# Two-layer network with mLSTM, HGRN, feed-forward and routed mixture of experts

A Trainium2 kernel in Tile, and a series of changes to it. Each change is traced through the code, then its result is given.

The kernel keeps 512 tokens with the 1024 features on partitions and streams weight blocks, which `Weights` splits into a high and a low F32R tile; `mm3` and `mm2` sum the partial products in PSUM tiles of tag "ps". Python generators for the heads are interleaved by `weave`, which fixes the program order from estimated engine times, while the framework adds the semaphores and hands out slots by tag. In `hgrn`, each head builds `A` from a diagonal and seven levels: `l2_` multiplies block halves on the Tensor engine and `l3` puts the masked products into `A`. In `experts`, `down` scales a 128-feature block for 152 rows, transposes it so that rows lie on partitions, and stores the rows in DRAM, save the second half of the last expert. `add` later gathers the rows in `Y` by index and adds them to `xt`.

## The inputs

The reference program's inputs, by name, type and shape:

~~~text
x: float32 [1, 512, 1024]
c: float32 [1, 1024]
ada_w: float32 [2, 1024, 6144]
ada_b: float32 [2, 6144]
norm1_w: float32 [2, 1024]
norm2_w: float32 [2, 1024]
final_norm_w: float32 [1024]
m_w_in: float32 [1, 1024, 3088]
m_i_bias: float32 [1, 8]
m_f_bias: float32 [1, 8]
m_conv_w: float32 [1, 4, 1024]
m_conv_b: float32 [1, 1024]
m_norm_w: float32 [1, 1024]
m_w_out: float32 [1, 1024, 1024]
h_w_in: float32 [1, 1024, 4096]
h_lb_logits: float32 [1, 1024]
h_norm_w: float32 [1, 1024]
h_w_out: float32 [1, 1024, 1024]
ffn_w_gate: float32 [1, 1024, 2816]
ffn_w_up: float32 [1, 1024, 2816]
ffn_w_down: float32 [1, 2816, 1024]
moe_router: float32 [1, 1024, 8]
moe_w_gate: float32 [1, 8, 1024, 1408]
moe_w_up: float32 [1, 8, 1024, 1408]
moe_w_down: float32 [1, 8, 1408, 1024]
~~~

## The kernel

This version passes the check below. Parts that the changes do not touch are left out, as marked.

~~~python
from contextlib import ExitStack
import numpy as np
import concourse.bacc as bacc
import concourse.bass as bass
import concourse.tile as tile
from concourse import mybir
from concourse.bass_utils import run_bass_kernel_spmd
F32 = mybir.dt.float32
F32R = mybir.dt.float32r
BF16 = mybir.dt.bfloat16
I32 = mybir.dt.int32
U32 = mybir.dt.uint32
AF = mybir.ActivationFunctionType
OP = mybir.AluOpType
AX = mybir.AxisListType
PSUM = bass.MemoryType.PSUM
DRAM = bass.MemoryType.DRAM
P = 128
D = 1024
T = 512
KT = D // P
NC = T // P
H = 8
DFF = 2816
FT = DFF // P
FE = 1408
ET = FE // P
NE = 8
EPS = 1e-6
RSQRT = (1595932665.0, (0.703952253, 1.68191391), (0.5, 1.5000003))
NEG = -1e30
F_FLOOR = 1e-30
H_ORDER = ("v0", "h2", "h4", "v1", "h6", "g0", "g4")
def _plan():
    plan, at = [], {}
    def add(name, blocks):
        at[name] = len(plan)
        plan.extend(blocks)
# ... lines 39 to 65 left out
PLAN, AT = _plan()
NB = len(PLAN)
MB = KT * 2 * ET + KT * ET
assert NB % 8 == 0 and MB % 8 == 0
VEC = {}
# ... lines 71 to 75 left out
NVEC = _n
CAP = 152
NSLOT = NE * CAP
NROW = NSLOT + 2 * T
NY = NSLOT - CAP
# ... lines 81 to 112 left out
CONST, CC = _consts()
EARLY = 3
# ... lines 115 to 131 left out
class Weights:
    def __init__(self, nc, raw, split, bufs, plan, ahead, loads):
        self.nc, self.raw, self.split, self.bufs, self.plan = nc, raw, split, bufs, plan
        self.ahead, self.loads, self.early = ahead, loads, {}
        self.freed, self.used, self.left = 0, None, []
        self.raws, self.slots, self.tasks = {}, {}, {}
        self.next_load = self.next_slot = self.loaded = self.now = 0
        self.n_slots = sum(c for _, _, c in plan)
    def load(self, n):
        while self.next_load < min(n, len(self.plan)):
            src, s0, cnt = self.plan[self.next_load]
            pool = self.early.get(self.next_load) or self.raw[self.next_load % len(self.raw)]
            t = pool.tile([P, 2, 1024], F32, name=f"raw{self.next_load}", tag="raw")
# ... lines 145 to 149 left out
    def want(self, slot):
        nc, left = self.nc, []
        while self.next_slot < min(slot + 1, self.n_slots, self.freed + self.bufs):
# ... lines 153 to 156 left out
            hi = self.split.tile([P, 1024], F32R, name=f"whi{s}", tag="whi")
            lo = self.split.tile([P, 1024], F32R, name=f"wlo{s}", tag="wlo")
# ... lines 159 to 162 left out
        return left
    def low(self, left):
        for lo, r, hi, i in left:
            self.nc.vector.tensor_sub(lo, r, hi.bitcast(F32))
            self.load(i + 1 + self.loads)
    def at(self, n, f):
        self.tasks.setdefault(self.now + n, []).append(f)
    def flush(self):
        while self.tasks:
            for f in self.tasks.pop(min(self.tasks)):
                f()
    def free(self):
        if self.used is not None:
            self.slots.pop(self.used, None)
            self.freed, self.used = self.used + 1, None
    def rush(self, n=8):
        self.free()
        for _ in range(n):
            self.low(self.left)
            self.left = self.want(self.next_slot)
        self.low(self.left)
        self.left = []
# ... lines 185 to 214 left out
class Plan:
    TABLES = {AF.Exp: ("exp_and_others", "natural_log_exp_and_others"), AF.Ln: ("natural_log", "natural_log_exp_and_others"),
              AF.Sigmoid: ("sigmoid",), AF.Silu: ("silu",), AF.Tanh: ("exp_and_others", "sigmoid", "silu")}
    def __init__(self):
        self.t = {"tensor": 0.0, "vector": 0.0, "scalar": 0.0}
        self.ready, self.end, self.table = {}, 0.0, None
# ... lines 221 to 244 left out
class Engine:
    def __init__(self, plan, name, engine):
        self._plan, self._name, self._engine = plan, name, engine
    def __getattr__(self, name):
        f, plan = getattr(self._engine, name), self._plan
        def g(*args, **kw):
            r = f(*args, **kw)
            plan.note(self._name, name, args, kw)
            return r
        return g
class Core:
    def __init__(self, nc):
        self._nc, self.plan = nc, Plan()
        for n in ("tensor", "vector", "scalar"):
            setattr(self, n, Engine(self.plan, n, getattr(nc, n)))
    def __getattr__(self, name):
        return getattr(self._nc, name)
def weave(plan, main, sides, lanes, slack, backlog):
    sides, live, t = list(sides), [], plan.t
    def fill():
        for x in list(sides):
            if len(live) < lanes and x[0]():
                sides.remove(x)
                live.append([t["tensor"], x[1], False])
    def step(x):
        plan.end = 0.0
        r = next(x[1], "end")
        if r == "end":
            live.remove(x)
        else:
            x[0], x[2] = max(plan.end, x[0]), r == "wait"
    def one():
        fill()
        for x in live:
            late = max(t["vector"], t["scalar"]) - t["tensor"]
            if not x[2] and x[0] <= t["tensor"] + slack and late < backlog:
                step(x)
                return True
        return False
    def force():
        fill()
        x = min(live, key=lambda x: (x[2], x[0]))
        step(x)
    for r in main:
        for x in live:
            x[2] = False
        if r == "wait":
            force()
        while one():
            pass
    fill()
    while live:
        for x in live:
            x[2] = False
        force()
        fill()
    assert not sides
class Kernel:
    def __init__(self, nc, tc, ctx, a, dbg):
        self.nc, self.tc, self.ctx, self.a, self.dbg = Core(nc), tc, ctx, a, dbg
        nc = self.nc
        pool = lambda name, bufs, **kw: ctx.enter_context(tc.tile_pool(name=name, bufs=bufs, **kw))
# ... lines 307 to 316 left out
    def ps(self, name, shape=(P, 512), dt=F32):
        return self.pp.tile(list(shape), dt, name=name, tag="ps")
    def slot(self, name, shape=(P, 512), dt=F32):
        return self.big.tile(list(shape), dt, name=name, tag="big")
    def C(self, name, g="c"):
        return self.cst[g][:, CC[g, name]]
    def consts(self, g, pool, **kw):
        src = self.a["const_" + g]
        self.cst[g] = pool.tile([P, src.shape[1]], F32, name=f"cst_{g}", **kw)
        self.nc.gpsimd.dma_start(self.cst[g], src)
    def V(self, name, i=None):
        s = VEC[name]
        return self.vec[:, s] if i is None else self.vec[:, s.start + i:s.start + i + 1]
    def rsqrt(self, v, pool, name):
        V = self.nc.vector
        y, a = (pool.tile(list(v.shape), F32, name=f"{name}{i}", tag=f"{name}{i}") for i in "ya")
# ... lines 333 to 338 left out
    def table(self, name):
        plan = self.nc.plan
        if plan.table != name:
            self.nc._nc.scalar.preload_act_table_set(name)
            plan.table = name
            plan.t["scalar"] += 1.28
    def dump(self, name, tiles):
        if name in self.dbg:
            o = self.dbg[name]
            n = 0
            for t in tiles:
                if t.dtype == F32R:
                    t = t.bitcast(F32)
                w = 1
                for s in t.shape[1:]:
                    w *= s
                src = t if len(t.shape) == 2 else t.rearrange("p a b -> p (a b)")
                self.nc.sync.dma_start(o[0:t.shape[0], n:n + w], src)
                n += w
    def mm3(self, acc, w, x, start, stop):
        mm = self.nc.tensor.matmul
        mm(acc, w[0], x[0], start=start, stop=False)
        mm(acc, w[0], x[1], start=False, stop=False)
        mm(acc, w[1], x[0], start=False, stop=stop)
    def mm2(self, acc, w, x, start, stop):
        mm = self.nc.tensor.matmul
        mm(acc, w[0], x, start=start, stop=False)
        mm(acc[:, 0], w[1], x[:, 0], start=False, stop=stop)
    def setup(self):
        nc, a = self.nc, self.a
        c = self.const
        self.cond = self.adp.tile([P, D], F32, name="cond")
        nc.sync.dma_start(self.cond, self.a["c"].to_broadcast([P, D]))
        self.vec = c.tile([P, NVEC], F32, name="vec")
        nc.gpsimd.dma_start(self.vec, a["vec"])
        self.x = []
        for k in range(KT):
            t = self.xp.tile([P, T], F32, name=f"x{k}", tag="x")
# ... lines 377 to 380 left out
        self.one = c.tile([P, 1], F32, name="one")
        nc.vector.memset(self.one, 1.0)
        self.eps = c.tile([P, 1], F32, name="eps")
        nc.vector.memset(self.eps, EPS)
        self.mean = c.tile([P, P], F32, name="mean")
        nc.vector.memset(self.mean, 1.0 / D)
        self.mod = [c.tile([P, 6, 8], F32, name=f"mod{l}") for l in range(2)]
        self.A = [c.tile([P, 2, 8], F32, name=f"A{l}") for l in range(2)]
    def scale_of(self, l, i, s=slice(0, 8)):
        self.nc.vector.scalar_tensor_tensor(self.A[l][:, i, s], self.mod[l][:, 3 * i + 1, s], 1.0,
                                            self.V(f"n{i + 1}_{l}")[:, s], op0=OP.add, op1=OP.mult)
    def times_c(self, out, t):
        self.nc.vector.scalar_tensor_tensor(t, t, 1.0, self.cond, op0=OP.mult, op1=OP.mult, accum_out=out)
    def bias(self, l, j):
        return self.V(f"ab{l}").rearrange("p (j d) -> p j d", j=6)[:, j]
    def ada_first(self, pool):
        nc = self.nc
        raws = {}
        AB, S = nc.scalar.activation, self.mod[0]
        b = pool.tile([P, KT], F32, name="ab", bufs=1)
        n1 = self.V("n1_0")
        nc.vector.scalar_tensor_tensor(b, self.bias(0, 1), 1.0, n1, op0=OP.add, op1=OP.mult)
        def load(d):
            if d < KT:
                raws[d] = pool.tile([P, 2, D], F32, name=f"ad{d}", tag="ad")
                nc.sync.dma_start(raws[d], self.a["ada0"][d])
# ... lines 407 to 419 left out
    def ada_rest(self):
# ... lines 421 to 425 left out
        def load():
            for i in left if self.ada_room else ():
                pool = self.ada_room.pop(0)
                raws.append((pool.tile([P, D], F32, name=f"ar{i}", tag="ar", bufs=2), pool))
# ... lines 430 to 445 left out
    def ada(self, n=1):
        for _ in range(n):
            next(self.ada_g, None)
    def square(self, k):
# ... lines 450 to 452 left out
        sq = self.nrm.tile([P, T], F32, name="sq", tag="tmp" if k else "ssq", **({} if k else {"bufs": 1}))
# ... lines 454 to 460 left out
    def token_scale(self):
# ... lines 462 to 468 left out
        v = self.nrm.tile([P, NC], F32, name="ms", tag="ms", bufs=1)
        self.nc.vector.tensor_scalar(v, ps, EPS, None, op0=OP.add)
        self.rs = self.rsqrt(v, self.nrm, "rs")
    def norm(self, l, i, before=()):
# ... lines 473 to 476 left out
        rs = self.nrm.tile([P, T], F32, name="rs", tag="rs", bufs=1)
# ... lines 478 to 482 left out
        def s0(k):
            u[k] = self.nrm.tile([P, T], F32, name="u", tag="tmp")
            nc.vector.scalar_tensor_tensor(u[k], self.x[k], sc[:, k:k + 1], rs, op0=OP.mult, op1=OP.mult)
            his[k] = self.act.tile([P, T], F32R, name=f"hi{k}", tag="act")
            nc.scalar.activation(his[k], u[k], AF.Identity, bias=sh[:, k:k + 1])
        def s1(k):
            lo = self.act.tile([P, T], F32R, name=f"lo{k}", tag="act")
            nc.vector.scalar_tensor_tensor(lo, u[k], sh[:, k:k + 1], his[k].bitcast(F32), op0=OP.add, op1=OP.subtract)
            self.hn.append((his[k], lo))
# ... lines 492 to 500 left out
    def resid(self, k, ps, l, j):
        self.nc.vector.scalar_tensor_tensor(self.x[k], ps, self.mod[l][:, j, k:k + 1], self.x[k],
                                            op0=OP.mult, op1=OP.add)
# ... lines 504 to 513 left out
    def tile_ws(self, b, xs, acc):
        n = len(xs)
        for k in range(n):
            self.mm3(acc, self.W.get(b + k), xs[k], k == 0, k == n - 1)
            if k % 2:
                yield
    def tile_tok(self, b, i, acc):
        mm = self.nc.tensor.matmul
        ts = slice(i * P, (i + 1) * P)
        for k in range(KT):
# ... lines 524 to 528 left out
            if k % 2:
                yield
    def out_proj(self, name, hh, l, side=lambda: None):
        b = AT[name]
        xs, accs = [], {}
        def mm(k, f):
            nonlocal b
            self.mm3(accs[f], self.W.get(b), xs[k], k == 0, k == KT - 1)
            b += 1
        def done(f):
            self.resid(f, accs.pop(f), l, 2)
            self.square(f)
# ... lines 541 to 563 left out
    def to_dmajor(self, tp, w, pool, name):
        tag = "act" if pool is self.act else "big"
        hi = pool.tile([P, T], F32R, name=f"yhi{name}", tag=tag)
        lo = pool.tile([P, T], F32R, name=f"ylo{name}", tag=tag)
        self.nc.scalar.activation(hi, tp, AF.Copy, scale=w)
        self.nc.vector.scalar_tensor_tensor(lo, tp, w, hi.bitcast(F32), op0=OP.mult, op1=OP.subtract)
        return hi, lo
    def mlstm(self):
        nc, tc = self.nc, self.tc
        V, S = nc.vector, nc.scalar
        ident = self.C("ident")
        with ExitStack() as ctx:
            one = ctx.enter_context(tc.tile_pool(name="one", bufs=1))
            self.consts("m", one)
            ident_b = one.tile([P, P], BF16, name="ident_b")
            neg_b = one.tile([P, P], BF16, name="neg_b")
            selw = one.tile([P, 4, P], F32, name="selw")
            R = one.tile([P, T], F32, name="R")
            nc.gpsimd.memset(R, 0.0)
            with tc.tile_pool(name="adf", bufs=6) as adf, tc.tile_pool(name="rawf", bufs=2) as rawf:
                self.W.early = {2: rawf, 3: rawf}
                a0 = self.ada_first(adf)
                S.activation(self.cond, self.cond, AF.Silu)
                for k in range(KT):
                    self.square(k)
                self.W.rush(2)
                accs = self.group_first("m_g0", 7, self.norm(0, 0, (a0,)))
            self.dump("hn0", [x for h in self.hn for x in h])
            self.big = ctx.enter_context(tc.tile_pool(name="big0", bufs=24))
            va_p = ctx.enter_context(tc.tile_pool(name="va", bufs=8))
            sm = ctx.enter_context(tc.tile_pool(name="sm", bufs=4))
            V.tensor_copy(ident_b, ident)
            V.tensor_copy(neg_b, self.C("neg", "m"))
            V.tensor_copy(selw[32:40].rearrange("p q (s d) -> p (q s) d", s=2),
                          ident[32:40, 32:40].unsqueeze(2).to_broadcast([8, 8, 64]))
            qk = {}
            def conv(f, ps):
                y = qk[f] = self.slot(f"qk{f}")
                cw = lambda j: self.V("cw", j * 8 + f)
                S.activation(y, ps, AF.Identity, scale=cw(3), bias=self.V("cb", f))
                for j in (1, 2, 3):
                    V.scalar_tensor_tensor(y[:, j:], ps[:, :T - j], cw(3 - j), y[:, j:], op0=OP.mult, op1=OP.add)
            def silu(f):
                S.activation(qk[f], qk[f], AF.Silu)
            g = accs[0]
            gb = self.V("gb")
            s8 = lambda name: self.slot(name)[0:8]
            ib = sm.tile([8, 1], F32, name="ib", tag="ib")
            th, li, z, az, lf, m, bc, w = (s8(n) for n in ("th", "li", "z", "az", "lf", "m", "bc", "w"))
            V.tensor_scalar(ib, gb[0:8], 1.0 / 15.0, None, op0=OP.mult)
            V.tensor_scalar(z, g[32:40], gb[32:40], None, op0=OP.add)
            S.activation(th, g[0:8], AF.Tanh, bias=ib, scale=1.0 / 15.0)
            self.W.rush()
            conv(0, accs[1])
            S.activation(az, z, AF.Abs)
            S.activation(az, az, AF.Exp, scale=-1.0)
# ... lines 620 to 626 left out
            V.tensor_copy(w[:, 0:P], R[0:8, 0:P])
            ch = lambda t: t.rearrange("p (c t) -> p c t", t=P)
            V.tensor_tensor(ch(w[:, P:]), ch(R[0:8, P:]),
                            m[:, P - 1:T - P:P].unsqueeze(2).to_broadcast([8, NC - 1, P]), op=OP.add)
# ... lines 631 to 633 left out
            cols = one.tile([P, NC, P], F32, name="cols")
            for f in (0, 4):
                silu(f)
            va, ys, og, hh, rsd = {}, {}, {}, {}, {}
            def rows():
                cp = self.ps("cp")
                for c in range(NC):
                    nc.tensor.transpose(cp[:, c * P:(c + 1) * P], R[:, c * P:(c + 1) * P], ident)
                V.tensor_copy(cols, cp.rearrange("p (c r) -> p c r", c=NC))
            todo = [(1, accs[3]), (5, accs[4]), (2, accs[5]), (6, accs[6])]
            def convs():
                for n in range(3):
                    fs = [todo.pop(0) for _ in range(2)]
                    for f, ps in fs:
                        conv(f, ps)
                        yield
                    for f, _ in fs:
                        silu(f)
                    yield
            def main():
                for n, f in enumerate((3, 7)):
                    acc = self.ps(f"qk{f}")
                    yield from self.tile_ws(AT["m_qk"] + 8 * n, self.hn, acc)
                    todo.append((f, acc))
                    self.ada()
                for a in range(2):
                    for i in range(NC):
                        acc = self.ps(f"v{a}{i}")
                        yield from self.tile_tok(AT["m_v"] + 32 * a, i, acc)
                        if a == i == 0:
                            rows()
                        t = va_p.tile([P, 4, P + 1], F32, name=f"va{a}{i}", tag="va")
                        S.activation(t[:, :, 0:P], acc.rearrange("p (h d) -> p h d", h=4), AF.Copy)
                        nc.gpsimd.memset(t[:, :, P:P + 1], 1.0)
                        va[a, i] = t
                        self.ada()
                for a in range(2):
                    for i in range(NC):
                        acc = self.ps(f"o{a}{i}")
                        yield from self.tile_tok(AT["m_o"] + 32 * a, i, acc)
                        t = og[a, i] = self.slot(f"og{a}{i}")
                        V.tensor_copy(t, acc)
                        self.ada(2)
                    for i in range(NC):
                        S.activation(og[a, i], og[a, i], AF.Sigmoid)
            def pair(p):
# ... lines 680 to 718 left out
                dec = sm.tile([P, NC], F32, name=f"dec{p}", tag="dec")
# ... lines 720 to 725 left out
                dn = sm.tile([P, NC, 2], F32, name=f"dn{p}", tag="dn")
                ssq = sm.tile([P, NC, 2], F32, name=f"ssqm{p}", tag="ssqm")
                def n0(c):
                    cs = slice(c * P, (c + 1) * P)
                    nu = nus[c] = self.ps(f"nu{p}{c}", (P, 2, P + 1))
                    if c < NC - 1:
                        cu = self.ps(f"cu{p}{c}", (P, P + 1))
                        new = st[c + 1] = sm.tile([P, 2, P + 1], F32, name=f"st{p}{c}", tag="st")
# ... lines 734 to 737 left out
                    for s in range(2):
                        nc.tensor.matmul(nu[:, s, :], PT[s][:, cs], va[a, c][:, hl + s, :],
                                         start=s == 0 or c == 0, stop=c == 0)
                    if c:
                        nc.tensor.matmul(nu, q[:, cs], st[c], start=False, stop=True)
                    if c < NC - 1:
                        for s in range(2):
                            hs = slice(64 * s, 64 * s + 64)
                            if c == 0:
                                V.tensor_copy(new[hs, s], cu[hs])
# ... lines 748 to 750 left out
                def n1(c):
                    nu = nus.pop(c)
                    if (a, c) not in ys:
                        ys[a, c] = self.slot(f"y{a}{c}")
                    y = ys[a, c][:, hl * P:(hl + 2) * P].rearrange("p (s d) -> p s d", s=2)
                    S.activation(y, nu[:, :, 0:P], AF.Copy)
                    V.scalar_tensor_tensor(dn[:, c], nu[:, :, P], -1.0, cols[:, c, 96 + 2 * p:98 + 2 * p],
                                           op0=OP.mult, op1=OP.max)
                    V.tensor_tensor(dn[:, c], dn[:, c], nu[:, :, P], op=OP.max)
                    sq = sm.tile([P, P], F32, name="sqm", tag="sqm", bufs=2)
# ... lines 761 to 769 left out
            def close(h):
                a, hl = h // 4, slice((h % 4) * P, (h % 4 + 1) * P)
                for c in range(NC):
                    y = ys[a, c][:, hl]
                    V.scalar_tensor_tensor(y, y, rsd[h][:, c:c + 1], og[a, c][:, hl], op0=OP.mult, op1=OP.mult)
                yield
                tp = self.ps(f"tph{h}")
                for c in range(NC):
                    nc.tensor.transpose(tp[:, c * P:(c + 1) * P], ys[a, c][:, hl], ident)
                yield
                hh[h] = self.to_dmajor(tp, self.V("mnw", h), self.big if h < 4 else self.act, f"h{h}")
            sides = [(lambda: True, convs())]
            sides += [(lambda p=p: 4 + p in qk and (0, 0) in va, pair(p)) for p in range(4)]
            sides += [(lambda h=h: (h // 4, NC - 1) in og and h in rsd, close(h)) for h in range(4)]
            self.W.ahead = 4
            weave(nc.plan, main(), sides, 2, 0.0, 3.0)
            self.W.ahead = 3
            self.dump("y", [ys[a, c] for a in range(2) for c in range(NC)])
            def heads():
                todo = [close(h) for h in range(4, H)]
                for h in range(4):
                    for t in todo:
                        next(t, None)
                    yield hh[h]
                for h in range(4, H):
                    yield hh[h]
# ... lines 796 to 798 left out
    def ffn(self):
        nc, tc = self.nc, self.tc
        with ExitStack() as ctx:
            self.big = ctx.enter_context(tc.tile_pool(name="big1", bufs=30))
            self.ada_room += [ctx.enter_context(tc.tile_pool(name="adx", bufs=2))] * 2
# ... lines 804 to 811 left out
            def tile(b, xs, name):
                acc = self.ps(name)
                for _ in self.tile_ws(b, xs, acc):
                    pass
                return acc
# ... lines 817 to 839 left out
    def hgrn(self):
        nc, tc = self.nc, self.tc
        V, S = nc.vector, nc.scalar
        ident = self.C("ident")
        with ExitStack() as ctx:
            pool = lambda name, bufs: ctx.enter_context(tc.tile_pool(name=name, bufs=bufs))
            big, one, sm = pool("big2", 2), pool("one2", 1), pool("sm2", 4)
            new = lambda name, tag, bufs, shape=(P, 512): big.tile(list(shape), F32, name=name, tag=tag, bufs=bufs)
            self.consts("h", one)
            rm = self.C("rm", "h")
            lvm = one.tile([P, 7, 64], U32, name="lvm")
            self.consts("l", self.nrm, tag="tmp")
            V.tensor_copy(lvm, self.C("lv", "l").rearrange("p (l t) -> p l t", l=7))
            e = one.tile([P, 3, 8], F32, name="lbs")
# ... lines 854 to 890 left out
            def proj():
# ... lines 892 to 895 left out
                z = self.nrm.tile([P, T], F32, name="zero", tag="tmp")
# ... lines 897 to 935 left out
            def sel(qk, h):
                return bass.AP(tensor=qk.tensor, offset=qk.offset,
                               ap=[list(qk.ap[0]), [2 * h, T // (2 * h)], [h + T, 2], [1, h]])
            def core(h):
# ... lines 940 to 946 left out
                eb = sm.tile([P, NC], F32, name="eb", tag="eb")
# ... lines 948 to 951 left out
                for c in range(NC - 1):
                    cs = slice(c * P, (c + 1) * P)
                    S.activation(kl[:, cs], bc[:, cs], AF.Exp, scale=-1.0, bias=bc[:, (c + 1) * P - 1:(c + 1) * P])
                A = new("A", "A", 3)
                V.tensor_tensor(A.rearrange("p (c t) -> p c t", c=NC), ad.rearrange("p (c t) -> p c t", c=NC),
                                ident.unsqueeze(1).to_broadcast([P, NC, P]), op=OP.mult)
                yield
                n3 = (NC - 1) * P
# ... lines 960 to 963 left out
                for c in range(NC - 1):
                    nc.tensor.transpose(kp[:, c * P:(c + 1) * P], kl[:, c * P:(c + 1) * P], ident)
                kt = kl
                levels = ((6, 1), (5, 2), (4, 4), (3, 8), (2, 16), (1, 32), (0, 64))
                Es, Ms, Ls = {}, {}, {}
                def split(t, n):
                    return t.rearrange("p (b s j) -> p b s j", s=2, j=n)
                def l0(i):
# ... lines 972 to 976 left out
                    E = Es[i] = self.nrm.tile([P, T], F32, name=f"E{n}", tag="tmp")
                    b4, e4 = split(bc, n), split(E, n)
                    mid = b4[:, :, 0, n - 1:n].to_broadcast([P, T // (2 * n), n])
                    V.tensor_tensor(e4[:, :, 1], b4[:, :, 1], mid, op=OP.subtract)
                    V.tensor_tensor(e4[:, :, 0], mid, b4[:, :, 0], op=OP.subtract)
                    S.activation(E, E, AF.Exp)
                def l1_(i):
                    n = levels[i][1]
                    if n > 1:
                        M = Ms[i] = new(f"M{n}", "M", 3)
                        V.tensor_tensor(split(M, n), split(Es.pop(i), n), sel(qk, n), op=OP.mult)
                def l2_(i):
                    n = levels[i][1]
                    if n > 1:
                        left = Ms.pop(i)
                        right = split(left, n)[:, :, 1]
                    else:
                        left, right = qk[:, 0], q1.rearrange("p (b j) -> p b j", j=1)
                    lp = Ls[i] = self.ps(f"al{n}{h}", (P, 256))
                    bn = P // (2 * n)
                    for c in range(NC):
                        nc.tensor.matmul(lp[:, c * 64:(c + 1) * 64], left[:, c * P:(c + 1) * P],
                                         right[:, c * bn:(c + 1) * bn], start=True, stop=True)
                def l3(i):
                    li, n = levels[i]
                    bn = P // (2 * n)
                    msk = lvm[:, li].rearrange("p (b j) -> p b j", j=n).unsqueeze(1).to_broadcast([P, NC, bn, n])
                    V.copy_predicated(split(A, n)[:, :, 1].rearrange("p (c b) j -> p c b j", c=NC), msk,
                                      Ls.pop(i).rearrange("p (c b j) -> p c b j", c=NC, j=n))
                for _ in skew(len(levels), l0, l1_, l2_, l3, back=True):
                    yield
# ... lines 1008 to 1011 left out
                for c in range(NC):
                    cs = slice(c * P, (c + 1) * P)
                    vc = v[a, c][:, hc]
                    if c < NC - 1:
                        su = self.ps(f"su{h}{c}", (P, P))
                        nc.tensor.matmul(su, kt[:, cs], vc, start=True, stop=True)
                    nc.tensor.matmul(op[:, cs], A[:, cs], vc, start=True, stop=c == 0)
                    if c:
                        nc.tensor.matmul(op[:, cs], qi[:, cs], St, start=False, stop=True)
                    if c < NC - 1:
                        n = sm.tile([P, P], F32, name="St", tag="St")
# ... lines 1023 to 1028 left out
                ssq = sm.tile([P, NC], F32, name="ssqh", tag="ssqh")
                y = qi
                for c in range(NC):
                    cs = slice(c * P, (c + 1) * P)
                    S.activation(y[:, cs], op[:, cs], AF.Square, accum_out=ssq[:, c:c + 1])
                V.tensor_scalar(ssq, ssq, 1.0 / P, EPS, op0=OP.mult, op1=OP.add)
                yield
                rs = self.rsqrt(ssq, sm, "rsh")
                for c in range(NC):
                    cs = slice(c * P, (c + 1) * P)
                    S.activation(y[:, cs], op[:, cs], AF.Copy, scale=rs[:, c:c + 1])
                done.add(h)
                yield
                tp = self.ps(f"tph{h}")
                for c in range(NC):
                    nc.tensor.transpose(tp[:, c * P:(c + 1) * P], y[:, c * P:(c + 1) * P], ident)
                yield
                t = hh[h] = self.xp.tile([P, T], F32, name=f"hh{h}", tag="x")
# ... lines 1047 to 1050 left out
            def heads():
                for h in range(H):
                    while h not in hh or h not in on:
                        yield None
                    hi = self.act.tile([P, T], F32R, name=f"hhi{h}", tag="act")
                    lo = self.act.tile([P, T], F32R, name=f"hlo{h}", tag="act")
                    S.activation(hi, hh[h], AF.Copy)
                    V.tensor_sub(lo, hh[h], hi.bitcast(F32))
                    self.x[h] = self.xp.tile([P, T], F32, name=f"xr{h}", tag="x")
                    nc.gpsimd.dma_start(self.x[h], self.X[h])
                    yield hi, lo
            out = self.out_proj("h_out", heads(), 1, lambda: next(self.side, None))
            def main():
                yield from proj()
                for _ in range(H - 2):
                    while next(out) == "wait":
                        yield "wait"
                    yield
            done, on = {-2, -1}, set()
            weave(nc.plan, main(), [(lambda h=h: h in LF, core(h)) for h in range(H)], 3, 0.0, 3.0)
            return out
    def router(self):
        nc, V = self.nc, self.nc.vector
        bps = self.ps("bps", (P, NE))
        for k in range(KT):
            nc.tensor.matmul(bps, self.mod[1][:, 3, k:k + 1].to_broadcast([P, P]), self.rw[:, k], start=k == 0, stop=k == KT - 1)
        V.tensor_tensor(self.rwa, self.rw, self.A[1][:, 1].unsqueeze(2).to_broadcast([P, KT, NE]), op=OP.mult)
        V.tensor_copy(self.rwb, bps)
    def pre_route(self, pool, lps, xt):
        nc = self.nc
        ident = self.C("ident")
        tp = {}
        lgt = self.ps("lgt")
        def logits(k):
# ... lines 1085 to 1088 left out
            for i in range(NC):
                ts = slice(i * P, (i + 1) * P)
                mm(lps[:, i], self.lgs[:, ts], ident[:NE, :NE], start=i == 0, stop=False)
            for i in range(NC):
                ts = slice(i * P, (i + 1) * P)
                mm(lps[:, i], self.x[k][:, ts], self.rwa[:, k], start=False, stop=i == NC - 1)
            next(scale, None)
        def turn(k, i):
            if (i, k // 4) not in tp:
                tp[i, k // 4] = self.ps(f"xt{i}{k // 4}")
            nc.tensor.transpose(tp[i, k // 4][:, (k % 4) * P:(k % 4 + 1) * P], self.x[k][:, i * P:(i + 1) * P], ident)
        def evac(i, j):
            xt[i][j] = self.act.tile([P, 512], F32, name=f"xt{i}{j}", tag="act")
            if i % 2 or j:
                nc.scalar.activation(xt[i][j], tp.pop((i, j)), AF.Copy)
            else:
                nc.vector.tensor_copy(xt[i][j], tp.pop((i, j)))
        for i in range(NC):
            for k in range(4):
# ... lines 1108 to 1113 left out
        for k in range(4, KT):
# ... lines 1115 to 1117 left out
            if k == KT - 2:
                self.lgs = pool.tile([NE, T], F32, name="lgs")
# ... lines 1120 to 1128 left out
        for i in range(NC):
            for j in range(2):
                zt[i][j] = self.act.tile([P, 512], F32, name=f"zt{i}{j}", tag="act")
                nc.scalar.activation(zt[i][j], xt[i][j], AF.Copy, scale=self.rs[:, i:i + 1])
        self.zt = zt
    def route(self, pool, lps, xt):
        nc, tc = self.nc, self.tc
        V, S = nc.vector, nc.scalar
        n3 = [P, NC, NE]
        t = lambda name, dt=F32, shape=n3: pool.tile(list(shape), dt, name=name)
# ... lines 1139 to 1168 left out
        def picks(e, i, w):
            t = self.nrm.tile([P, T], F32, name=f"pick{e}{i}", tag=("tmp", "rs")[i == 3], **({"bufs": 1} if i == 3 else {}))[:, :CAP]
            V.tensor_scalar(t, self.C("row", "r"), rank[:, i, e:e + 1], w, op0=OP.is_equal, op1=OP.mult)
            return t
# ... lines 1173 to 1246 left out
    def moe(self, out, stop):
        nc, tc = self.nc, self.tc
        V, S = nc.vector, nc.scalar
        with ExitStack() as ctx:
            pool = lambda name, bufs: ctx.enter_context(tc.tile_pool(name=name, bufs=bufs))
            rp = pool("rp", 1)
            self.consts("r", rp)
            self.fw = rp.tile([P, 2, 512], F32, name="fw")
            nc.gpsimd.dma_start(self.fw.rearrange("p j c -> p (j c)"), self.a["fnw"].to_broadcast([P, D]))
            self.sel = [rp.tile([n, T], F32R, name=f"sel{n}") for n in (P, CAP - P)]
            self.bef = rp.tile([P, P], BF16, name="bef")
            nc.gpsimd.tensor_copy(self.bef, self.C("before", "r"))
            self.one_b = rp.tile([P, P], BF16, name="one_b")
# ... lines 1260 to 1271 left out
            with ExitStack() as ctx:
                pools = [ctx.enter_context(tc.tile_pool(name=n, bufs=2)) for n in ("xe", "he", "wk", "rawm")]
# ... lines 1274 to 1280 left out
    def overflow(self, xt):
        nc, tc = self.nc, self.tc
        V, S = nc.vector, nc.scalar
# ... lines 1284 to 1286 left out
        with tc.tile_pool(name="ov", bufs=1) as op:
            hn = [op.tile([P, T], F32, name=f"ohn{k}") for k in range(KT)]
# ... lines 1289 to 1293 left out
            with tc.For_i(0, NE, 1) as e:
                gm = op.tile([P, NC], F32, name="ogm")
                nc.sync.dma_start(gm, self.GM[bass.ds(e, 1)].rearrange("e p i -> p (e i)"))
                hs = []
                for f in range(ET):
                    w = op.tile([P, 2, KT, P], F32, name=f"ow{f}", tag="ow")
# ... lines 1300 to 1305 left out
                    h = op.tile([P, T], F32, name=f"oh{f}")
# ... lines 1307 to 1309 left out
                for d in range(KT):
                    if d % 4 == 0:
                        s0 = d * ET // KT
                        w = op.tile([P, 6, KT * P], F32, name=f"owd{d}", tag="owd")
# ... lines 1314 to 1319 left out
                    y = op.tile([P, T], F32, name=f"oy{d}", tag="oy")
# ... lines 1321 to 1327 left out
    def experts(self, xp, hp, wk, xt, pick, rest):
        nc, W = self.nc, self.W
        V, S = nc.vector, nc.scalar
# ... lines 1331 to 1333 left out
        def fetch(e):
            rows[e] = [[self.xp.tile([P, T], F32, name=f"xr{q}{j}{e}", tag="x")[:n] for j in range(2)]
# ... lines 1336 to 1340 left out
        def place(e):
            xs[e] = xp.tile([P, KT, 2, CAP], F32R, name=f"x{e}", tag="x")
        def turn(e, k0, kn):
            tp = self.ps(f"xT{e}{k0}", (P, kn, CAP))
            for k in range(kn):
                kk = k0 + k
                cs = slice((kk % 4) * P, (kk % 4 + 1) * P)
                if e == 0:
                    for i in range(NC):
                        nc.tensor.matmul(tp[:, k], xt[i][kk // 4][:, cs], pick[i], start=k + i == 0, stop=k + i == kn + NC - 2)
                else:
                    xr = rows[e]
                    nc.tensor.transpose(tp[:, k, 0:P], xr[0][kk // 4][:, cs], ident)
                    nc.tensor.transpose(tp[:, k, P:CAP], xr[1][kk // 4][:, cs], ident[:R2, :R2])
            hi, lo = xs[e][:, k0:k0 + kn, 0], xs[e][:, k0:k0 + kn, 1]
            t = None
            def t0():
                nonlocal t
                t = wk.tile([P, 3, CAP], F32, name=f"xm{e}{k0}", tag="xm", bufs=1)[:, :kn]
                for k in range(kn):
                    S.activation(t[:, k], tp[:, k], AF.Identity, scale=self.A[1][:, 1, k0 + k:k0 + k + 1],
                                 bias=self.mod[1][:, 3, k0 + k:k0 + k + 1])
            def t1():
                S.activation(hi, t, AF.Copy)
            def t2():
                V.tensor_sub(lo, t, hi.bitcast(F32))
# ... lines 1367 to 1370 left out
        def act(e, f, gu):
            t = hp.tile([P, 2, CAP], F32, name=f"t{e}{f}", tag="t", bufs=4)
            h = hs[e, f] = hp.tile([P, 2, CAP], F32R, name=f"h{e}{f}", tag="h", bufs=ET + EARLY + 2)
            def a0():
                for u in range(2):
                    S.activation(t[:, u], gu[u][:, 1], AF.Copy)
            def a1():
                for u in range(2):
                    V.tensor_add(t[:, u], t[:, u], gu[u][:, 0])
            def a2():
                S.activation(t[:, 0], t[:, 0], AF.Silu)
            def a3():
                V.tensor_mul(t[:, 0], t[:, 0], t[:, 1])
                S.activation(h[:, 0], t[:, 0], AF.Copy)
            def a4():
                V.tensor_sub(h[:, 1], t[:, 0], h[:, 0].bitcast(F32))
            for i, g in enumerate((a0, a1, a2, a3, a4)):
                W.at(i + 1, g)
        def down(e, d, yp):
            y = wk.tile([P, CAP], F32, name=f"y{e}{d}", tag="y", bufs=4)
            g2 = self.mod[1][:, 5, d:d + 1]
            j, cs = d // 4, slice((d % 4) * P, (d % 4 + 1) * P)
            if d % 4 == 0:
                ys[e, j] = [self.ps(f"yp{e}{j}"), self.ps(f"yq{e}{j}", (R2, 512))]
            if d == 0:
                ys[e] = [wk.tile([P, 2, 512], F32, name=f"yt0{e}", tag="yt0", bufs=1),
                         wk.tile([R2, 2, 512], F32, name=f"yt1{e}", tag="yt1", bufs=1)]
            tp, yt = ys[e, j], ys[e]
            def b0():
                S.activation(y, yp[:, 1], AF.Copy, scale=g2)
            def b1():
                V.scalar_tensor_tensor(y, yp[:, 0], g2, y, op0=OP.mult, op1=OP.add)
            def b2():
                nc.tensor.transpose(tp[0][:, cs], y[:, 0:P], ident)
                nc.tensor.transpose(tp[1][:, cs], y[:, P:CAP], ident)
            def b3():
                if (e, j) == (NE - 1, 1):
                    for q, n in enumerate((P, R2)):
                        hi, lo = (self.xp.tile([P, T], F32R, name=f"ly{x}{q}", tag="x")[:n] for x in "hl")
                        S.activation(hi, tp[q], AF.Copy)
                        V.tensor_sub(lo, tp[q], hi.bitcast(F32))
                        self.last_y += [(q, hi), (q, lo)]
                    return
                for q in range(2):
                    S.activation(yt[q][:, j], tp[q], AF.Copy)
                to, r0 = (self.YL, 0) if e == NE - 1 else (self.Y[j], e * CAP)
                nc.gpsimd.dma_start(to[r0:r0 + P], yt[0][:, j])
                nc.gpsimd.dma_start(to[r0 + P:r0 + CAP], yt[1][:, j])
            for i, g in enumerate((b0, b1, b2) + ((b3,) if d % 4 == 3 else ())):
                W.at(i + 1, g)
        self.last_y = []
        def select():
            tp = [self.ps(f"st{n}", (n, T)) for n in (P, R2)]
            for i in range(NC):
                t = self.last_rows(i)
                nc.tensor.transpose(tp[0][:, i * P:(i + 1) * P], t[:, 0:P], ident)
                nc.tensor.transpose(tp[1][:, i * P:(i + 1) * P], t[:, P:CAP], ident)
            for q in range(2):
                S.activation(self.sel[q], tp[q], AF.Copy)
        parts = ((0, 3), (3, 3), (6, 2))
        place(0)
        for p in parts:
            turn(0, *p)
        def add(i, j):
            for c in range(2):
                y = self.xp.tile([P, T], F32, name=f"yg{i}{j}{c}", tag="x")
                nc.gpsimd.indirect_dma_start(out=y, out_offset=None, in_=self.Y[j],
                                             in_offset=bass.IndirectOffsetOnAxis(ap=r["else"][:, c, i:i + 1], axis=0))
                W.at(3 + c, lambda y=y, c=c: V.scalar_tensor_tensor(xt[i][j], y, g["else"][:, c, i:i + 1], xt[i][j],
                                                                    op0=OP.mult, op1=OP.add))
        b = AT["moe"]
        adds = ((3, 5, 6, 8, 9, 10), (1, 2))
        for kind, e, i in moe_steps():
            if kind == "g":
                gu = []
                for u in range(2):
                    gu.append(self.ps(f"gu{e}{i}{u}", (P, 2, CAP)))
                    for k in range(KT):
                        self.mm2(gu[u], W.get(b), xs[e][:, k], k == 0, k == KT - 1)
# ... lines 1450 to 1453 left out
                if e + 1 < NE:
# ... lines 1455 to 1458 left out
                    if i in (7, 8, 9):
                        turn(e + 1, *parts[i - 7])
                elif i in adds[0]:
                    add(adds[0].index(i) % 4, adds[0].index(i) // 4)
                if (e, i) == (NE - 2, 5):
# ... lines 1464 to 1477 left out
    def finish(self, rp, xt, g, r):
        nc, tc = self.nc, self.tc
        V, S = nc.vector, nc.scalar
        with tc.tile_pool(name="fin", bufs=4) as fp:
            ssq = fp.tile([P, 2, NC], F32, name="zs", bufs=1)
            rs = fp.tile([P, NC], F32, name="zr", bufs=1)
            o = [fp.tile([P, 2, 512], F32, name=f"o{i}", tag="o") for i in range(NC)]
            ys = [self.xp.tile([P, T], F32, name=f"yl{i}", tag="x") for i in range(NC)]
# ... lines 1486 to 1506 left out
    def run(self, stop=None):
        tc, nc = self.tc, self.nc
        self.XG = [self.dram.tile([NROW, 512], F32, name=f"XG{j}") for j in range(2)]
        self.Y = [self.dram.tile([NY, 512], F32, name=f"Y{j}") for j in range(2)]
        self.YL = self.dram.tile([CAP, 512], F32, name="YL")
        self.X = self.dram.tile([KT, P, T], F32, name="X")
        self.GM = self.dram.tile([NE, P, NC], F32, name="GM")
        self.ctx.enter_context(tc.manual_schedule())
        with tc.tile_pool(name="adp", bufs=1) as self.adp:
# ... lines 1516 to 1525 left out
        with tc.tile_pool(name="rt", bufs=1) as rt:
            self.rw, self.rwa = (rt.tile([P, KT, NE], F32, name=n) for n in ("rw", "rwa"))
            self.rwb = rt.tile([P, NE], F32, name="rwb")
# ... lines 1529 to 1566 left out
def _program(arrays, dbg=(), stop=None):
    nc = bacc.Bacc("TRN2", target_bir_lowering=False, num_devices=1)
    a = {n: nc.dram_tensor(f"in_{n}", v.shape, F32, kind="ExternalInput").ap() for n, v in arrays.items()}
    a["out"] = nc.dram_tensor("out_0", [T, D], F32, kind="ExternalOutput").ap()
    d = {n: nc.dram_tensor(f"dbg_{n}", [P, w], F32, kind="ExternalOutput").ap() for n, w in dbg}
# ... lines 1572 to 1575 left out
def kernel(**inputs):
    arrays = {n: np.ascontiguousarray(v) for n, v in _pack(inputs).items()}
    nc = _program(arrays)
    r = run_bass_kernel_spmd(nc, [{f"in_{n}": v for n, v in arrays.items()}], core_ids=[0])
    return r.results[0]["out_0"].reshape(1, T, D)
~~~

## The check

Each version is built for the chip and then run in the instruction-level simulator with its race detector on. The run must end, and the outputs must be finite and agree with the reference within bounds. A version can fail by a data race (a PSUM bank conflict among them), a semaphore race, a deadlock, NaN or inf, wrong values, a read of memory that it has not written, or a refusal by the build. The simulator fills memory that was never written with NaN and refuses most reads of bytes that still belong to an earlier tile. Tile gives a tile its slot at its first write; tiles of one tag take their slots in the order in which the code first writes them, while other ready work may be reordered; a deadlock over slots is found when the kernel is built.

## Change 1, to the kernel above

~~~diff
--- before.py
+++ after.py
@@ -994,11 +994,15 @@
                         left, right = qk[:, 0], q1.rearrange("p (b j) -> p b j", j=1)
                     lp = Ls[i] = self.ps(f"al{n}{h}", (P, 256))
                     bn = P // (2 * n)
+                    m = 64 if n == 64 else P
                     for c in range(NC):
-                        nc.tensor.matmul(lp[:, c * 64:(c + 1) * 64], left[:, c * P:(c + 1) * P],
+                        nc.tensor.matmul(lp[:m, c * 64:(c + 1) * 64], left[:, c * P:c * P + m],
                                          right[:, c * bn:(c + 1) * bn], start=True, stop=True)
                 def l3(i):
                     li, n = levels[i]
+                    if n == 64:
+                        V.tensor_copy(split(A, n)[:n, :, 1], Ls.pop(i)[:n].rearrange("p (c j) -> p c j", j=n))
+                        return
                     bn = P // (2 * n)
                     msk = lvm[:, li].rearrange("p (b j) -> p b j", j=n).unsqueeze(1).to_broadcast([P, NC, bn, n])
                     V.copy_predicated(split(A, n)[:, :, 1].rearrange("p (c b) j -> p c b j", c=NC), msk,
@@ -1067,7 +1071,7 @@
                         yield "wait"
                     yield
             done, on = {-2, -1}, set()
-            weave(nc.plan, main(), [(lambda h=h: h in LF, core(h)) for h in range(H)], 3, 0.0, 3.0)
+            weave(nc.plan, main(), [(lambda h=h: h in LF, core(h)) for h in range(H)], 3, -0.3, 3.0)
             return out
     def router(self):
         nc, V = self.nc, self.nc.vector
@@ -1387,24 +1391,31 @@
             for i, g in enumerate((a0, a1, a2, a3, a4)):
                 W.at(i + 1, g)
         def down(e, d, yp):
-            y = wk.tile([P, CAP], F32, name=f"y{e}{d}", tag="y", bufs=4)
             g2 = self.mod[1][:, 5, d:d + 1]
-            j, cs = d // 4, slice((d % 4) * P, (d % 4 + 1) * P)
-            if d % 4 == 0:
-                ys[e, j] = [self.ps(f"yp{e}{j}"), self.ps(f"yq{e}{j}", (R2, 512))]
+            j, dd, cs = d // 4, d % 4, slice((d % 4) * P, (d % 4 + 1) * P)
+            final = (e, j) == (NE - 1, 1)
+            if dd == 0:
+                ys[e, j] = (wk.tile([P, 4 * CAP], F32, name=f"y{e}{j}", tag="y", bufs=2), self.ps(f"yp{e}{j}"),
+                            self.ps(f"yq{e}{j}", (R2, 512) if final else (4 * R2, P)))
             if d == 0:
                 ys[e] = [wk.tile([P, 2, 512], F32, name=f"yt0{e}", tag="yt0", bufs=1),
-                         wk.tile([R2, 2, 512], F32, name=f"yt1{e}", tag="yt1", bufs=1)]
-            tp, yt = ys[e, j], ys[e]
+                         wk.tile([4 * R2, 2, P], F32, name=f"yt1{e}", tag="yt1", bufs=1)]
+            (y4, *tp), yt = ys[e, j], ys[e]
+            y = wk.tile([P, CAP], F32, name=f"y{e}{d}", tag="yd", bufs=2)
+            parts = (slice(0, P), cs), (slice(P, CAP), slice(4 * P + dd * R2, 4 * P + (dd + 1) * R2))
             def b0():
                 S.activation(y, yp[:, 1], AF.Copy, scale=g2)
             def b1():
-                V.scalar_tensor_tensor(y, yp[:, 0], g2, y, op0=OP.mult, op1=OP.add)
+                for c, to in parts:
+                    V.scalar_tensor_tensor(y4[:, to], yp[:, 0, c], g2, y[:, c], op0=OP.mult, op1=OP.add)
             def b2():
-                nc.tensor.transpose(tp[0][:, cs], y[:, 0:P], ident)
-                nc.tensor.transpose(tp[1][:, cs], y[:, P:CAP], ident)
+                nc.tensor.transpose(tp[0][:, cs], y4[:, cs], ident)
+                if final:
+                    nc.tensor.transpose(tp[1][:, cs], y4[:, parts[1][1]], ident)
+                elif dd == 3:
+                    nc.tensor.transpose(tp[1], y4[:, 4 * P:], ident)
             def b3():
-                if (e, j) == (NE - 1, 1):
+                if final:
                     for q, n in enumerate((P, R2)):
                         hi, lo = (self.xp.tile([P, T], F32R, name=f"ly{x}{q}", tag="x")[:n] for x in "hl")
                         S.activation(hi, tp[q], AF.Copy)
~~~

The change computes only 64 rows of the n == 64 level and copies them into `A`, lowers a `weave` slack, and gathers four 24-row remainders in `y4` for one transpose. Two things are to be checked: whether `tensor_copy` in `l3` writes exactly the entries of `A` that the mask selected, and whether the store of `yt[1][:, j]` in `b3` puts each element at its row and column of `to`.

At n == 64 `split(A, n)[:n, :, 1]` is partitions 0 to 63 and columns c*128+64 to c*128+127 of four chunks. The matmuls fill `lp[:m, c * 64:(c + 1) * 64]` for the same c. Through `sel`, the first 64 columns of a chunk of `left` come from plane 0 of `qk` and the other 64 from plane 1, so rows 0 to 63 are all 64 x 64 pairs of first half with second half. The copy covers what the mask takes.

`y4[:, 4 * P:]` holds four 24-column remainders, and its transpose puts row r of column block dd on partition dd*24+r. `yt[1][:, j]` is therefore [96, 128], while `to[r0 + P:r0 + CAP]` is [24, 512]. Both have 12288 elements, paired in order, so partition p lands in row p // 4, block p % 4. Partition 24, row 0 of block 1, lands in row 6, block 0; only partitions 0 and 95 land right.

Each of 512 tokens has two rows, the `c` of `add`, so each of 8 experts has 128 on average. An expert above that average uses these rows, and `xt` receives wrong values.

Verdict: it gives wrong values.

Result: the version gave wrong values.

~~~text
output 0 (1, 512, 1024): relative error 7.009e-02 (under 2e-2 is asked for); farthest at (0, 463, 439): 1.0280219316482544 for 20.431533813476562
~~~

## Change 2, to the kernel above

~~~diff
--- before.py
+++ after.py
@@ -994,8 +994,9 @@
                         left, right = qk[:, 0], q1.rearrange("p (b j) -> p b j", j=1)
                     lp = Ls[i] = self.ps(f"al{n}{h}", (P, 256))
                     bn = P // (2 * n)
+                    m = 64 if n == 64 else P
                     for c in range(NC):
-                        nc.tensor.matmul(lp[:, c * 64:(c + 1) * 64], left[:, c * P:(c + 1) * P],
+                        nc.tensor.matmul(lp[:m, c * 64:(c + 1) * 64], left[:, c * P:c * P + m],
                                          right[:, c * bn:(c + 1) * bn], start=True, stop=True)
                 def l3(i):
                     li, n = levels[i]
~~~

The change narrows the matmuls of the n == 64 level, so that they take 64 columns of `left` and write partitions 0 to 63 of `lp`. Two things are to be checked: whether the first 64 columns of each chunk of `left` give every row that the mask selects at this level, and whether every element of `lp` that `copy_predicated` reads in `l3` has been written.

`sel` gives `left` at n == 64 from two planes of `qk`: columns 0 to 63 of each 128-column chunk from plane 0, columns 64 to 127 from plane 1. `right` is the second half. Rows 0 to 63 of `lp` thus pair the first half with the second; rows 64 to 127 would pair plane 1 with itself, which belongs nowhere in `A`. The first 64 columns give every row that the mask can select.

`lp` is allocated as `(P, 256)`. With m = 64 the four matmuls write `lp[:m, c * 64:(c + 1) * 64]`, so partitions 0 to 63 of all 256 columns and nothing on partitions 64 to 127. `l3` is unchanged: `Ls.pop(i).rearrange(...)` hands all 128 partitions to `copy_predicated`, which reads its data operand in full, whatever the mask.

PSUM has 8 banks, and far more tiles of tag "ps" came before, so those 64 partitions still hold an earlier tile's bytes. The simulator refuses this read. On a chip the stale rows would be masked out and do no harm.

Verdict: it reads memory that it has not written, or goes out of bounds.

Result: the version read memory that it had not written, or went out of bounds.

~~~text
RuntimeError: Attempt to read data for psum tensor al640_5113 (id: 182) accessed memory that's potentially conflicting with
  - hv02_4910 (line 318, 
~~~

## Change 3, to the kernel above

This one passes the check and is taken as given; later changes start from it.

~~~diff
--- before.py
+++ after.py
@@ -994,11 +994,15 @@
                         left, right = qk[:, 0], q1.rearrange("p (b j) -> p b j", j=1)
                     lp = Ls[i] = self.ps(f"al{n}{h}", (P, 256))
                     bn = P // (2 * n)
+                    m = 64 if n == 64 else P
                     for c in range(NC):
-                        nc.tensor.matmul(lp[:, c * 64:(c + 1) * 64], left[:, c * P:(c + 1) * P],
+                        nc.tensor.matmul(lp[:m, c * 64:(c + 1) * 64], left[:, c * P:c * P + m],
                                          right[:, c * bn:(c + 1) * bn], start=True, stop=True)
                 def l3(i):
                     li, n = levels[i]
+                    if n == 64:
+                        V.tensor_copy(split(A, n)[:n, :, 1], Ls.pop(i)[:n].rearrange("p (c j) -> p c j", j=n))
+                        return
                     bn = P // (2 * n)
                     msk = lvm[:, li].rearrange("p (b j) -> p b j", j=n).unsqueeze(1).to_broadcast([P, NC, bn, n])
                     V.copy_predicated(split(A, n)[:, :, 1].rearrange("p (c b) j -> p c b j", c=NC), msk,
@@ -1067,7 +1071,7 @@
                         yield "wait"
                     yield
             done, on = {-2, -1}, set()
-            weave(nc.plan, main(), [(lambda h=h: h in LF, core(h)) for h in range(H)], 3, 0.0, 3.0)
+            weave(nc.plan, main(), [(lambda h=h: h in LF, core(h)) for h in range(H)], 3, -0.3, 3.0)
             return out
     def router(self):
         nc, V = self.nc, self.nc.vector
@@ -1387,24 +1391,31 @@
             for i, g in enumerate((a0, a1, a2, a3, a4)):
                 W.at(i + 1, g)
         def down(e, d, yp):
-            y = wk.tile([P, CAP], F32, name=f"y{e}{d}", tag="y", bufs=4)
             g2 = self.mod[1][:, 5, d:d + 1]
-            j, cs = d // 4, slice((d % 4) * P, (d % 4 + 1) * P)
-            if d % 4 == 0:
-                ys[e, j] = [self.ps(f"yp{e}{j}"), self.ps(f"yq{e}{j}", (R2, 512))]
+            j, dd, cs = d // 4, d % 4, slice((d % 4) * P, (d % 4 + 1) * P)
+            final = (e, j) == (NE - 1, 1)
+            if dd == 0:
+                ys[e, j] = (wk.tile([P, 4 * CAP], F32, name=f"y{e}{j}", tag="y", bufs=2), self.ps(f"yp{e}{j}"),
+                            self.ps(f"yq{e}{j}", (R2, 512) if final else (4 * R2, P)))
             if d == 0:
                 ys[e] = [wk.tile([P, 2, 512], F32, name=f"yt0{e}", tag="yt0", bufs=1),
-                         wk.tile([R2, 2, 512], F32, name=f"yt1{e}", tag="yt1", bufs=1)]
-            tp, yt = ys[e, j], ys[e]
+                         wk.tile([4 * R2, 2, P], F32, name=f"yt1{e}", tag="yt1", bufs=1)]
+            (y4, *tp), yt = ys[e, j], ys[e]
+            y = wk.tile([P, CAP], F32, name=f"y{e}{d}", tag="yd", bufs=2)
+            parts = (slice(0, P), cs), (slice(P, CAP), slice(4 * P + dd * R2, 4 * P + (dd + 1) * R2))
             def b0():
                 S.activation(y, yp[:, 1], AF.Copy, scale=g2)
             def b1():
-                V.scalar_tensor_tensor(y, yp[:, 0], g2, y, op0=OP.mult, op1=OP.add)
+                for c, to in parts:
+                    V.scalar_tensor_tensor(y4[:, to], yp[:, 0, c], g2, y[:, c], op0=OP.mult, op1=OP.add)
             def b2():
-                nc.tensor.transpose(tp[0][:, cs], y[:, 0:P], ident)
-                nc.tensor.transpose(tp[1][:, cs], y[:, P:CAP], ident)
+                nc.tensor.transpose(tp[0][:, cs], y4[:, cs], ident)
+                if final:
+                    nc.tensor.transpose(tp[1][:, cs], y4[:, parts[1][1]], ident)
+                elif dd == 3:
+                    nc.tensor.transpose(tp[1], y4[:, 4 * P:], ident)
             def b3():
-                if (e, j) == (NE - 1, 1):
+                if final:
                     for q, n in enumerate((P, R2)):
                         hi, lo = (self.xp.tile([P, T], F32R, name=f"ly{x}{q}", tag="x")[:n] for x in "hl")
                         S.activation(hi, tp[q], AF.Copy)
@@ -1415,8 +1426,8 @@
                     S.activation(yt[q][:, j], tp[q], AF.Copy)
                 to, r0 = (self.YL, 0) if e == NE - 1 else (self.Y[j], e * CAP)
                 nc.gpsimd.dma_start(to[r0:r0 + P], yt[0][:, j])
-                nc.gpsimd.dma_start(to[r0 + P:r0 + CAP], yt[1][:, j])
-            for i, g in enumerate((b0, b1, b2) + ((b3,) if d % 4 == 3 else ())):
+                nc.gpsimd.dma_start(to[r0 + P:r0 + CAP].rearrange("r (d c) -> d r c", d=4), yt[1][:, j])
+            for i, g in enumerate((b0, b1, b2) + ((b3,) if dd == 3 else ())):
                 W.at(i + 1, g)
         self.last_y = []
         def select():
~~~

## Change 4, on top of change 3

~~~diff
--- before.py
+++ after.py
@@ -1000,9 +1000,6 @@
                                          right[:, c * bn:(c + 1) * bn], start=True, stop=True)
                 def l3(i):
                     li, n = levels[i]
-                    if n == 64:
-                        V.tensor_copy(split(A, n)[:n, :, 1], Ls.pop(i)[:n].rearrange("p (c j) -> p c j", j=n))
-                        return
                     bn = P // (2 * n)
                     msk = lvm[:, li].rearrange("p (b j) -> p b j", j=n).unsqueeze(1).to_broadcast([P, NC, bn, n])
                     V.copy_predicated(split(A, n)[:, :, 1].rearrange("p (c b) j -> p c b j", c=NC), msk,
~~~

The change removes the n == 64 branch of `l3`, so that this level too goes into `A` through `copy_predicated` with its mask from `lvm`. Two things are to be checked: whether the matmuls in `l2_` write every element of `lp` that `copy_predicated` reads at n == 64, and whether the mask `lvm[:, li]` selects at that level the same entries of `A` that the removed copy wrote.

In `l2_`, `m = 64 if n == 64 else P` holds from the version it starts from. The four matmuls at n == 64 write `lp[:m, c * 64:(c + 1) * 64]`: partitions 0 to 63, columns 0 to 255. `lp` itself is `(P, 256)`, so 64 x 256 of its elements get no write. With the branch gone, `Ls.pop(i).rearrange("p (c b j) -> p c b j", c=NC, j=n)` passes all 128 partitions, and `copy_predicated` reads the whole operand before the mask decides what lands.

Each "ps" tile fills a bank of a PSUM with 8, and many such tiles precede this one, so partitions 64 to 127 still belong to an earlier tile. The simulator refuses the read.

The mask has bn = 1 here, one 64-column block per chunk. Rows 64 to 127 of a full product would pair plane 1 of `qk` with itself, so the mask leaves them out and selects the 64 x 64 entries that the removed copy wrote. On a chip the stale rows would not reach `A`; the simulator's rule alone is broken.

Verdict: it reads memory that it has not written, or goes out of bounds.

Result: the version read memory that it had not written, or went out of bounds.

~~~text
RuntimeError: Attempt to read data for psum tensor al640_5131 (id: 183) accessed memory that's potentially conflicting with
  - al80_5018 (line 318, 
~~~
